# A change to a kernel

A Trainium2 kernel in Tile. Each change is traced through the code before it is run; then its result is given, and at the end why.

## The inputs

From the reference program:

~~~python
D_MODEL = 2048
BATCH = 1
SEQ = 256
DEPTH = 1
RWKV_HEAD_DIM = 64
RWKV_HEADS = (D_MODEL // 2) // RWKV_HEAD_DIM
RWKV_DIM = RWKV_HEADS * RWKV_HEAD_DIM
DECAY_LORA = 64
ICLR_LORA = 64
GATE_LORA = 160
ATTN_HEAD_DIM = 64
ATTN_Q_HEADS = (D_MODEL // 2) // ATTN_HEAD_DIM
ATTN_KV_HEADS = max(1, ATTN_Q_HEADS // 8)
ATTN_GROUP = ATTN_Q_HEADS // ATTN_KV_HEADS
WINDOW = 128
FFN_DIM = 4 * D_MODEL
NORM_EPS = 1e-6
RWKV_GN_EPS = 64e-5
N_BRANCHES = 2
RWKV_COLS = 3 * RWKV_DIM + DECAY_LORA + ICLR_LORA + GATE_LORA
ATTN_Q_COLS = ATTN_Q_HEADS * ATTN_HEAD_DIM
ATTN_KV_COLS = ATTN_KV_HEADS * ATTN_HEAD_DIM
ATTN_COLS = ATTN_Q_COLS + 2 * ATTN_KV_COLS
GATE_COLS = N_BRANCHES * D_MODEL
IN_COLS = RWKV_COLS + ATTN_COLS + GATE_COLS
kernel_name = "hybrid_rwkv7_swa_sink_alibi_block"
_first_inputs = setup_inputs
~~~

The reference program's inputs, by name, type and shape:

~~~text
x: float32 [1, 256, 2048]
c: float32 [1, 2048]
w_ada: float32 [1, 2048, 12288]
b_ada: float32 [1, 12288]
norm1_gain: float32 [1, 2048]
w_in: float32 [1, 2048, 8736]
b_in: float32 [1, 8736]
rwkv_mix: float32 [1, 3360]
rwkv_w0: float32 [1, 1024]
rwkv_w2: float32 [1, 64, 1024]
rwkv_a0: float32 [1, 1024]
rwkv_a2: float32 [1, 64, 1024]
rwkv_g2: float32 [1, 160, 1024]
rwkv_k_k: float32 [1, 1024]
rwkv_k_a: float32 [1, 1024]
rwkv_r_k: float32 [1, 16, 64]
rwkv_ln_w: float32 [1, 1024]
rwkv_ln_b: float32 [1, 1024]
attn_sinks: float32 [1, 16]
w_branch_rwkv: float32 [1, 1024, 2048]
w_branch_attn: float32 [1, 1024, 2048]
w_out: float32 [1, 2048, 2048]
norm2_gain: float32 [1, 2048]
w_up: float32 [1, 2048, 8192]
w_down: float32 [1, 8192, 2048]
final_gain: float32 [2048]
~~~

## The kernel

This version passes the check below. Parts that the changes do not touch are left out, as marked.

~~~python
import math
from contextlib import ExitStack
import numpy as np
import concourse.bass as bass
import concourse.tile as tile
from concourse import mybir
from concourse._compat import with_exitstack
F32 = mybir.dt.float32
F32R = mybir.dt.float32r
AF = mybir.ActivationFunctionType
ALU = mybir.AluOpType
AX = mybir.AxisListType
PSUM = bass.MemoryType.PSUM
P = 128
T = 256
D = 2048
KC = D // P
C = 1024
FFN = 4 * D
HQ = 16
WIN = 128
L = 64
RAWB = 3
NMM = 4
NSUM = 2
NG1 = 2
RATE_BG2 = 0.5
RATE_BG = 0.7
RATE_ADA = 1.0
RATE_ATT = 1.0
RATE_RW = 1.3
WAIT16 = 3
CSPLIT = 0
ASPLIT = 0
SEQ_ATT = 0
PE_SEGS = ()
NCH = T // L
NORM_EPS = 1e-6
GN_EPS = 64e-5
KAPPA = -math.exp(-0.5)
O_R, O_K, O_V, O_WD, O_GD = 0, 1024, 2048, 3072, 3200
O_Q, O_AK, O_GR, O_GA = 3360, 4384, 4640, 6688
K_ID, K_BO, K_MT, K_B2, K_LV, K_DI, K_RS, K_ON, K_I16 = 0, 128, 256, 384, 386, 450, 834, 1094, 1222
K_N = 1478
def _constants():
    k = np.zeros((P, K_N), np.float32)
    p = np.arange(P)
    k[:, K_ID:K_ID + P] = np.eye(P)
    k[:, K_BO:K_BO + P] = (p[:, None] // L) == (p[None, :] // L)
    s = (p % L)[:, None]
    t = np.arange(L)[None, :]
    k[:, K_MT:K_MT + L] = t > s
    k[:, K_MT + L:K_MT + 2 * L] = t >= s
    k[:, K_B2:K_B2 + 2] = (p[:, None] // L) == np.arange(2)[None, :]
    tt_, ss_ = s, t
    k[:, K_LV:K_LV + L] = (tt_ // 32 == ss_ // 32) & ((tt_ // 16) % 2 == 1) & ((ss_ // 16) % 2 == 0)
    k[:, K_I16:K_I16 + 256] = np.eye(16).reshape(1, -1)
    q = p[:, None]
    j = np.arange(P)[None, :]
    far = np.float32(1e30)
    own = np.where(q >= j, q - j, far)
    k[:, K_DI:K_DI + P] = own
    k[:, K_DI + 2 * P:K_DI + 3 * P] = own
    dp = q + WIN - j
    k[:, K_DI + P:K_DI + 2 * P] = np.where((dp >= 0) & (dp < WIN), dp, far)
    rs = np.ones((NCH, L + 1), np.float32)
    rs[:, 0] = 0
    k[:, K_RS:K_RS + NCH * (L + 1)] = rs.reshape(1, -1)
    k[:, K_ON:K_ON + P] = 1.0
    return k
@with_exitstack
def hybrid_block(ctx: ExitStack, tc, x, c, w_ada, b_ada, norm1_gain, w_in, b_in, rwkv_mix, rwkv_w0,
# ... lines 73 to 76 left out
    V, S, G, TE = nc.vector, nc.scalar, nc.gpsimd, nc.tensor
    const = ctx.enter_context(tc.tile_pool(name="const", bufs=1))
    wp = ctx.enter_context(tc.tile_pool(name="wp", bufs=2))
    hp = ctx.enter_context(tc.tile_pool(name="hp", bufs=1))
    mm = ctx.enter_context(tc.tile_pool(name="mm", bufs=NMM, space=PSUM))
    ax = ctx.enter_context(tc.tile_pool(name="ax", bufs=8 - NMM, space=PSUM))
    uid = [0]
    def nm(s):
        uid[0] += 1
        return f"{s}_{uid[0]}"
    def ps_mm():
        return mm.tile([P, 512], F32, tag="mm", name=nm("mm"))
    def ps_ax():
        return ax.tile([P, 512], F32, tag="ax", name=nm("ax"))
    kt = const.tile([P, K_N], F32, name="kt")
    nc.sync.dma_start(kt[:, 0:P], consts[:, 0:P])
    ident = kt[:, K_ID:K_ID + P]
    bones = kt[:, K_BO:K_BO + P]
    ones = kt[:, K_ON:K_ON + P]
    colA = const.tile([P, P], F32, name="colA")
    colB = const.tile([P, 72], F32, name="colB")
    colC = const.tile([P, 96], F32, name="colC")
    cpad = const.tile([P, KC, 32], F32, name="cpad")
    omm = const.tile([P, 27], F32, name="omm")
    bom = const.tile([P, 27], F32, name="bom")
    sc1 = const.tile([P, KC], F32, name="sc1")
    sh1 = const.tile([P, KC], F32, name="sh1")
    sc2 = const.tile([P, KC], F32, name="sc2")
    sh2 = const.tile([P, KC], F32, name="sh2")
    gtc = const.tile([P, 2 * KC], F32, name="gtc")
    kam = const.tile([P, 8], F32, name="kam")
    sinkb = const.tile([P, HQ], F32, name="sinkb")
    A_BR, A_BL, A_BQ, A_BK, A_BG, A_MX, A_ML, A_G1, A_C = 0, 24, 27, 35, 37, 69, 93, 96, 112
    B_W0, B_A0, B_KK, B_KA, B_RK, B_LW, B_LB, B_G2 = 0, 8, 16, 24, 32, 40, 48, 56
    mx_ctx = ExitStack()
    mx = mx_ctx.enter_context(tc.tile_pool(name="mx", bufs=1, reuse_waits="tile"))
    def tl(tag, shape=(T,), bufs=1, dt=F32):
        return mx.tile([P] + list(shape), dt, tag=tag, bufs=bufs, name=nm(tag))
    def ada_tile(seg, part, q):
        t = wp.tile([P, 4, 512], F32, tag="raw", bufs=RAWB, name=nm("ada"))
        nc.sync.dma_start(t[:], w_ada[q * 512:(q + 1) * 512, seg * D + part * 512:seg * D + (part + 1) * 512]
                          .rearrange("(a p) n -> p a n", p=P))
        return t
    rowA = tl("vt", (P,), 2)
    rowB = tl("bt", (P,), 2)
    rowC = tl("kt", (P,), 2)
    rowc = tl("vt", (P,), 2)
    G.memset(rowA[:], 0.0)
    G.memset(cpad[:], 0.0)
    def rows(dst, r0, src, n):
        S.dma_start(dst[r0:r0 + n, :], src.rearrange("(a b) -> a b", b=P))
    nc.sync.dma_start(rowc[0:16, :], c.rearrange("(a b) -> a b", b=P))
    ahead = [ada_tile(1, 0, q) for q in range(RAWB)]
    xt = [tl("tt", (D,), 2) for _ in range(2)]
    for tb in range(2):
        nc.sync.dma_start(xt[tb][:], x[tb * P:(tb + 1) * P, :])
    nc.sync.dma_start(kt[:, P:], consts[:, P:])
    rows(rowA, A_G1, norm1_gain, 16)
    rows(rowC, 0, b_ada, 96)
    rows(rowA, A_BR, b_in[0:3328], 26)
    S.dma_start(rowA[26:27, 0:32], b_in[3328:3360].rearrange("(a b) -> a b", a=1))
    rows(rowA, A_BQ, b_in[O_Q:O_Q + 42 * P], 42)
    rows(rowA, A_MX, rwkv_mix[0:3328], 26)
    S.dma_start(rowA[95:96, 0:32], rwkv_mix[3328:3360].rearrange("(a b) -> a b", a=1))
    for r0, src, n in ((B_W0, rwkv_w0, 8), (B_A0, rwkv_a0, 8), (B_KK, rwkv_k_k, 8),
                       (B_KA, rwkv_k_a, 8), (B_RK, rwkv_r_k, 8), (B_LW, rwkv_ln_w, 8),
                       (B_LB, rwkv_ln_b, 8), (B_G2, norm2_gain, 16)):
        rows(rowB, r0, src, n)
    S.dma_start(sinkb[:], attn_sinks.rearrange("(a b) -> a b", a=1).broadcast_to([P, HQ]))
    pc = ps_ax()
    TE.transpose(pc[:, 0:KC], rowc[0:KC, :], kt[0:KC, K_ID:K_ID + KC])
    S.activation(cpad[:, :, 0], pc[:, 0:KC], AF.Sigmoid)
    V.tensor_tensor(cpad[:, :, 0], cpad[:, :, 0], pc[:, 0:KC], op=ALU.mult)
    for row, colt, n in ((rowA, colA, P), (rowC, colC, 96), (rowB, colB, 72)):
        pa = ps_ax()
        TE.transpose(pa[:, 0:n], row[0:n, :], kt[0:n, K_ID:K_ID + n])
        V.tensor_copy(colt[:], pa[:, 0:n])
    V.tensor_scalar(kam[:], colB[:, B_KA:B_KA + 8], -1.0, 1.0, op0=ALU.mult, op1=ALU.add)
    V.tensor_scalar(omm[:], colA[:, A_MX:A_MX + 27], -1.0, 1.0, op0=ALU.mult, op1=ALU.add)
    V.tensor_tensor(bom[:], omm[:], colA[:, 0:27], op=ALU.mult)
    def ada_sum(acc, n, dst, c0, seg, gain):
        ps = ps_ax()
        for j in range(n):
            TE.matmul(ps[:, j:j + 1], lhsT=acc[:, j * P:(j + 1) * P], rhs=ones[:, 0:1], start=True, stop=True)
        o = dst[:, c0:c0 + n]
        V.tensor_tensor(o, ps[:, 0:n], colC[:, seg * KC + c0:seg * KC + c0 + n], op=ALU.add)
        if gain is not None:
            V.scalar_tensor_tensor(o, in0=o, scalar=1.0, in1=gain[:, c0:c0 + n], op0=ALU.add, op1=ALU.mult)
    def ada_pe(seg, part, dst, gain):
        pg = ps_ax()
        for q in range(4):
            t = ahead.pop(0) if ahead else ada_tile(seg, part, q)
            for a in range(4):
                TE.matmul(pg[32 * a:32 * a + 32, :], lhsT=cpad[:, 4 * q + a, :], rhs=t[:, a, :],
                          start=(q == 0), stop=(q == 3))
            yield
        acc = wp.tile([P, 512], F32, tag="acc", bufs=2, name=nm("acc"))
        S.copy(acc[:], pg[:])
        ada_sum(acc, 4, dst, 4 * part, seg, gain)
    def ada_dve(seg, part, dst, gain):
        acc = wp.tile([P, 512], F32, tag="acc", bufs=2, name=nm("acc"))
# ... lines 178 to 187 left out
        ada_sum(acc, 4, dst, 4 * part, seg, gain)
    def ada_vec(seg, dst, gain=None):
        for part in range(4):
            yield from (ada_pe if seg in PE_SEGS else ada_dve)(seg, part, dst, gain)
    def drain(g):
        for _ in g:
            pass
    def rows_of(dst, wide, cols):
        V.tensor_copy(wide[:], cols.unsqueeze(2).broadcast_to([P, KC, P]))
        for j in range(4):
            ps = ps_ax()
            for i in range(4):
                TE.matmul(ps[:, i * P:(i + 1) * P], lhsT=wide[:, 4 * j + i, :], rhs=ident, start=True, stop=True)
            S.copy(dst[:, j * 512:(j + 1) * 512], ps[:])
# ... lines 202 to 204 left out
    def advance(queue):
        while queue:
            try:
                next(queue[0])
                return
            except StopIteration:
                queue.pop(0)
    def pulse():
        for n, queue in (("bg", bg), ("att", att), ("rw", rw)):
            owed[n] += rate[n]
            while owed[n] >= 1.0:
                owed[n] -= 1.0
                advance(queue)
    def finish(queue):
        while queue:
            advance(queue)
    def split(raw, n, width):
        step = max(1, 1024 // width)
        for a in range(0, n, step):
            m = min(step, n - a)
            hi = wp.tile([P, m, width], F32R, tag="whi", bufs=4, name=nm("whi"))
            lo = wp.tile([P, m, width], F32R, tag="wlo", bufs=4, name=nm("wlo"))
            S.copy(hi[:], raw[:, a:a + m, :])
            V.tensor_tensor(lo[:], raw[:, a:a + m, :], hi[:].bitcast(F32), op=ALU.subtract)
            yield a, m, hi, lo
    def feed(w, k0, nk, cols, blocks, xh, xl, begin, end):
        width = sum(m for _, _, m in blocks)
        raw = wp.tile([P, nk, width], F32, tag="raw", bufs=RAWB, name=nm("raw"))
# ... lines 233 to 247 left out
    def cols_product(w, kblocks, c0, widths, xh, xl):
        ps = ps_mm()
        for k0 in range(0, kblocks, 8):
            feed(w, k0, 8, [(c0, sum(widths))], [(ps, j, m) for j, m in enumerate(widths)], xh, xl, 0, kblocks - 1)
        return ps
    def rows_product(w, kb0, kblocks, c0, uh, ul):
        pss = [ps_mm(), ps_ax()]
        wv = w.rearrange("(kc p) n -> p kc n", p=P)
        for k0 in range(0, kblocks, 4):
            raw = wp.tile([P, 4, 512], F32, tag="raw", bufs=RAWB, name=nm("raw"))
            nc.sync.dma_start(raw[:], wv[:, kb0 + k0:kb0 + k0 + 4, c0:c0 + 512])
            for a, n, hi, lo in split(raw, 4, 512):
                for kk in range(n):
                    k = k0 + a + kk
                    for tb in range(2):
                        sl = slice(tb * P, (tb + 1) * P)
                        for i, (uu, wt) in enumerate(((uh, hi), (uh, lo), (ul, hi))):
                            TE.matmul(pss[tb][:], lhsT=uu(k)[:, sl], rhs=wt[:, kk, :],
                                      start=(k == 0 and i == 0), stop=(k == kblocks - 1 and i == 2))
            pulse()
        return pss
    st_s = tl("m", (20,), 4)
    sq = hp.tile([P, 8, T], F32, tag="hA0", name="sq")[:].rearrange("p a b -> p (a b)")
    xn_ = [tl("ar", (4, T), 2) for _ in range(2)] + [tl(n, (2, T), 2) for n in ("vt", "bt") for _ in range(2)]
    def xnT(k, n=1):
        t, o = (xn_[k // 4], k % 4) if k < 8 else (xn_[2 + (k - 8) // 2], k % 2)
        return t[:, o:o + n, :].rearrange("p a b -> p (a b)")
    def rstd_of(dst, ss, n, eps):
        V.tensor_scalar(dst, ss, 1.0 / n, eps, op0=ALU.mult, op1=ALU.add)
        S.activation(dst, dst, AF.Sqrt)
        V.reciprocal(dst, dst)
    for tb in range(2):
        S.activation(sq, xt[tb][:], AF.Square, accum_out=st_s[:, tb:tb + 1])
    rstd_of(st_s[:, 2:4], st_s[:, 0:2], D, NORM_EPS)
    S.activation(xt[0][:], xt[0][:], AF.Copy, scale=st_s[:, 2:3])
    V.tensor_scalar(xt[1][:], xt[1][:], st_s[:, 3:4], None, op0=ALU.mult)
    for k2 in range(KC // 2):
        ps = ps_ax()
        for i in range(2):
            for tb in range(2):
                k = 2 * k2 + i
                TE.transpose(ps[:, i * T + tb * P:i * T + (tb + 1) * P], xt[tb][:, k * P:(k + 1) * P], ident)
        S.copy(xnT(2 * k2, 2), ps[:])
    def halves(what):
        ts = [[hp.tile([P, 8, T], F32R, tag=f"{n}{i}", name=nm(what)) for i in range(2)] for n in ("hA", "hB")]
        return [(lambda k, t=t: t[k // 8][:, k % 8, :]) for t in ts]
    hA, hB = halves("h")
    def flat(t, g=0):
        return t[:, 2 * g:2 * g + 2, :].rearrange("p a b -> p (a b)")
    def modulated(part):
        gemv = ada_pe if part == 0 else ada_dve
        yield from gemv(1, part, sc1, colA[:, A_G1:A_G1 + KC])
        yield from gemv(0, part, sh1, None)
        for k in range(4 * part, 4 * part + 4):
            t = xnT(k)
            V.tensor_scalar(t, t, sc1[:, k:k + 1], sh1[:, k:k + 1], op0=ALU.mult, op1=ALU.add)
            S.copy(hA(k), t)
            V.tensor_tensor(hB(k), t, hA(k).bitcast(F32), op=ALU.subtract)
    e_l, e_k, e_r, e_v, e_kv, e_q = [ps_mm() for _ in range(NMM)] + [ps_ax() for _ in range(6 - NMM)]
    kept = ((e_l, O_WD, e_kv, O_AK), (e_k, O_K, e_r, O_R), (e_v, O_V, e_q, O_Q))
    q8 = const.tile([P, 8], F32, name="q8")
    V.tensor_scalar(q8[:], colA[:, A_BQ:A_BQ + 8], 0.125, None, op0=ALU.mult)
    grd = tc.dram_tile([16, P, 2 * T], F32, name="grd")
    qd = tc.dram_tile([4, P, 2 * T], F32, name="qd")
    rkvd = tc.dram_tile([6, P, 2 * T], F32, name="rkvd")
# ... lines 313 to 317 left out
    rest = [(t_s1, 0), (t_s1, 1), (t_s2, 0), (t_s2, 1)] + rest
    def shifted(dst, ps, m, j):
        mix, om = colA[0:m, A_MX + j:A_MX + j + 1], omm[0:m, j:j + 1]
        S.activation(dst[:, 1:T], ps[:, 1:T], AF.Identity, bias=colA[0:m, j:j + 1], scale=om)
        S.activation(dst[:, 0:1], ps[:, 0:1], AF.Identity, bias=bom[0:m, j:j + 1], scale=om)
        V.scalar_tensor_tensor(dst[:, 1:T], in0=ps[:, 0:T - 1], scalar=mix, in1=dst[:, 1:T],
                               op0=ALU.mult, op1=ALU.add)
    tw = mx.tile([P, T], F32, name="tw")
    sgd = mx.tile([P, T], F32, name="sgd")
    sgd2 = mx.tile([32, T], F32, name="sgd2")
    HS = [slice(0, L), slice(L, 2 * L)]
    sbd = [[[mx.tile([P, P], F32, name=nm("sbd")) for _ in range(2)] for i in range(2)] for j in range(2)]
    for j in range(2):
        for i in range(2):
            for t in sbd[j][i]:
                G.memset(t[:], 0.0)
    def c4(t):
        return t.rearrange("p (c t) -> p c t", c=NCH)
    def chunk(c):
        return slice(c * L, (c + 1) * L)
    def zipped(gens):
        gens = list(gens)
        while gens:
            for g in list(gens):
                try:
                    next(g)
                except StopIteration:
                    gens.remove(g)
            yield
    yrd = tc.dram_tile([4, P, T], F32, name="yrd")
    yr, spilled = {}, set()
    A_RKV = (("k", 8), ("r", 0), ("v", 16))
    def prep(ss, st, scr):
# ... lines 351 to 355 left out
        for i in range(2):
            b = 2 * ss + i
            kT, rT, vT = [st["in"][:, n, i, :] for n in range(3)]
            p4 = tl("p4", (4 * T + NCH,), 2)
            aT, eN, kk = [p4[:, o * T:(o + 1) * T] for o in range(3)]
            eP = p4[:, 3 * T:].rearrange("p (c t) -> p c t", c=NCH)
            def col(o):
                return colB[:, o + b:o + b + 1]
            lw = tl("lw", (P,), 2)
            cl = slice(b * P, (b + 1) * P)
            nc.sync.dma_start(lw[0:L, :], rwkv_w2[:, cl])
            nc.sync.dma_start(lw[L:P, :], rwkv_a2[:, cl])
            p1 = ps_ax()
            TE.matmul(p1[:, 0:T], lhsT=lw[0:L, :], rhs=tw[0:L, :], start=True, stop=True)
            p2 = ps_ax()
            TE.matmul(p2[:, 0:T], lhsT=lw[L:P, :], rhs=tw[L:P, :], start=True, stop=True)
            G.memset(eP[:, :, 0:1], 0.0)
            S.activation(eP[:, :, 1:], c4(p1[:, 0:T]), AF.Sigmoid, bias=col(B_W0), scale=1.0)
            S.activation(aT, p2[:, 0:T], AF.Sigmoid, bias=col(B_A0), scale=1.0)
            yield
            S.activation(kk, kT, AF.Square, scale=col(B_KK))
            pn = ps_ax()
            for tb in range(2):
                TE.matmul(pn[:, 2 * tb:2 * tb + 2], lhsT=kk[:, tb * P:(tb + 1) * P], rhs=kt[:, K_B2:K_B2 + 2],
                          start=True, stop=True)
            rn = tl("rn", (4,), 2)
            V.tensor_scalar(rn[:], pn[:, 0:4], 1e-24, None, op0=ALU.max)
            S.activation(rn[:], rn[:], AF.Sqrt)
            V.reciprocal(rn[:], rn[:])
            rx = tl("yn", (4, L), 2)
            S.copy(rx[:], rn[:].unsqueeze(2).broadcast_to([P, 4, L]))
            cs = tl("cs", (NCH, L + 1), 2)
            V.tensor_tensor_scan(cs[:].rearrange("p c t -> p (c t)"), data0=kt[:, K_RS:K_RS + NCH * (L + 1)],
                                 data1=p4[:, 3 * T:], initial=0.0,
                                 op0=ALU.mult, op1=ALU.add)
            gi = g4[:, i, :]
            V.tensor_copy(gi[:, 0:NCH], cs[:, :, 32])
            V.tensor_tensor(cs[:], cs[:], gi[:, 0:NCH].unsqueeze(2).broadcast_to([P, NCH, L + 1]), op=ALU.subtract)
            S.activation(eP, cs[:], AF.Exp, scale=KAPPA)
            S.activation(c4(eN), cs[:, :, 1:], AF.Exp, scale=-KAPPA)
            V.tensor_tensor(gi[:, 4:7], cs[:, 0:3, L], gi[:, 1:4], op=ALU.add)
            S.activation(gi[:, 4:7], gi[:, 4:7], AF.Exp, scale=KAPPA)
            yield
            pn = ps_ax()
            for tb in range(2):
                TE.matmul(pn[:, tb * P:(tb + 1) * P],
                          lhsT=rx[:, 2 * tb:2 * tb + 2, :].rearrange("p a b -> p (a b)"), rhs=ident,
                          start=True, stop=True)
            V.scalar_tensor_tensor(kk, in0=kT, scalar=col(B_KK), in1=pn[:, 0:T], op0=ALU.mult, op1=ALU.mult)
            km = tl("km", (T,), 2)
            S.activation(km[:], aT, AF.Identity, bias=kam[:, b:b + 1], scale=col(B_KA))
            V.tensor_tensor(km[:], km[:], kT, op=ALU.mult)
            V.tensor_tensor(ar[:, i, :, 0, :], c4(kk), eP[:, :, 0:L], op=ALU.mult)
            bn = tl("cs", (T,), 2)
            V.scalar_tensor_tensor(bn[:], in0=kk, scalar=-1.0, in1=aT, op0=ALU.mult, op1=ALU.mult)
            V.tensor_tensor(bn[:], bn[:], eN, op=ALU.mult)
            ke = eN
            V.tensor_tensor(ke, km[:], eN, op=ALU.mult)
            V.tensor_tensor(ar[:, i, :, 1, :], c4(rT), eP[:, :, 1:], op=ALU.mult)
            V.scalar_tensor_tensor(km[:], in0=rT, scalar=col(B_RK), in1=km[:], op0=ALU.mult, op1=ALU.mult)
            yield
            while "sums" not in spilled:
                print("wait sums")
                yield
            if i == 0:
                st["tt"] = tt = tl("tt", (8, 2, P), 2)
            mt = kt[:, K_MT:K_MT + P].rearrange("p (o n) -> p o n", o=1).broadcast_to([P, NCH, P])
            for h in range(2):
                pT = ps_ax()
                for c in range(NCH):
                    cp, p = c // 2, c % 2
                    a2 = ar[HS[h], i, c].rearrange("p a b -> p (a b)")
# ... lines 428 to 477 left out
        for _ in range(WAIT16):
            yield
    U8 = range(8)
    def levels(st, dd):
        tt = st["tt"]
        W = dd[:, 8:12].rearrange("p a x n -> p (a x) n")
# ... lines 484 to 491 left out
        for x_ in range(2):
# ... lines 493 to 516 left out
    def chain(j, st, dd):
# ... lines 518 to 520 left out
        for c in range(NCH):
            cp, p = c // 2, c % 2
            R = HS[p]
# ... lines 524 to 545 left out
            for i in range(2):
# ... lines 547 to 572 left out
                if c:
                    TE.matmul(pR[R, 320:320 + P], lhsT=ar[:, i, c, 1, :], rhs=Sm[:], start=False,
                              stop=True, skip_group_check=True)
                S.copy(y[R, i, cp, :], pR[R, 320:320 + P])
            yield
    def norm(ss, st):
        y = st["y"][:].rearrange("p i c n -> p i (c n)")
        for i in range(2):
            b = 2 * ss + i
            bs = tl("bs", (NCH, 6), 2)
            mv = tl("mv", (NCH, 2), 2)
            for c in range(NCH):
                V.bn_stats(bs[:, c, :], y[:, i, chunk(c)])
                V.bn_aggr(mv[:, c, :], bs[:, c, :])
            rd = tl("rd", (NCH,), 2)
            V.tensor_scalar(rd[:], mv[:, :, 1], GN_EPS, None, op0=ALU.add)
            S.activation(rd[:], rd[:], AF.Sqrt)
            V.reciprocal(rd[:], rd[:])
            for c in range(NCH):
                V.tensor_scalar(y[:, i, chunk(c)], y[:, i, chunk(c)], mv[:, c, 0:1], rd[:, c:c + 1],
                                op0=ALU.subtract, op1=ALU.mult)
            lg = tl("lg", (2, P), 2)
            cl = slice(b * P, (b + 1) * P)
            nc.sync.dma_start(lg[:, 0, :], rwkv_g2[0:P, cl])
            nc.sync.dma_start(lg[0:32, 1, :], rwkv_g2[P:P + 32, cl])
            yield
            pF = ps_ax()
            for cp in range(2):
                TE.transpose(pF[:, cp * P:(cp + 1) * P], y[:, i, cp * P:(cp + 1) * P], ident)
            TE.matmul(pF[:, T:], lhsT=lg[:, 0, :], rhs=sgd[:], start=True, stop=False)
            TE.matmul(pF[:, T:], lhsT=lg[0:32, 1, :], rhs=sgd2[:], start=False, stop=True)
            yo = tl("yn", (T,), 2)
            S.activation(yo[:], pF[:, 0:T], AF.Identity, bias=colB[:, B_LB + b:B_LB + b + 1],
# ... lines 606 to 613 left out
    def split_y(b, yo):
        S.copy(yr["hi"][:, b, :], yo)
        V.tensor_tensor(yr["lo"][:, b, :], yo, yr["hi"][:, b, :].bitcast(F32), op=ALU.subtract)
    def rwkv(in0, in1):
        inp, last = [in0, in1], []
        for ss in (0, 2):
# ... lines 620 to 644 left out
    kd = mx.tile([P, 2, T], F32, name="kd")
    vtok = mx.tile([P, 2, P], F32, name="vtok")
    yad = tc.dram_tile([8, P, T], F32, name="yad")
    def attention(qb, qT):
# ... lines 649 to 663 left out
        def m2(i):
            return m[:, 4 * i:4 * i + 4].rearrange("p (o h) -> p o h", o=2)
        V.tensor_tensor(m2(0), m2(0), sk, op=ALU.max)
        V.tensor_scalar(m[:, 4:8], m[:, 0:4], -1.0, None, op0=ALU.mult)
        V.tensor_tensor(m2(2), sk, m2(0), op=ALU.subtract)
# ... lines 669 to 703 left out
        yield
    def pair(q2, qT=None):
        if qT is None:
            qT = tl("qa", (2, T), 2)
            nc.sync.dma_start(flat(qT), qd[q2])
        two = [attention(2 * q2 + i, qT[:, i]) for i in range(2)]
        if SEQ_ATT:
            for g in two:
                yield from g
        else:
            yield from zipped(two)
    def begin_heads():
        shifted(tw, e_l[:, 0:T], P, 24)
        S.activation(tw[0:L, :], tw[0:L, :], AF.Tanh)
        shifted(sgd, e_l[:, T:2 * T], P, 25)
        S.activation(sgd[:], sgd[:], AF.Sigmoid)
        in0, in1 = [tl("in", (3, 2, T), 2) for _ in range(2)]
        for n, ((_, a_b), e) in enumerate(zip(A_RKV, (e_k, e_r, e_v))):
            for i in range(2):
                shifted(in0[:, n, i, :], e[:, i * T:(i + 1) * T], P, a_b + i)
        for n, (_, a_b) in enumerate(A_RKV):
# ... lines 725 to 728 left out
    def begin_attention():
        kvf = tl("sT", (2, T), 2)
        for i in range(2):
            S.activation(kvf[:, i, :], e_kv[:, i * T:(i + 1) * T], AF.Identity,
                         bias=colA[:, A_BK + i:A_BK + i + 1], scale=1.0)
        q0 = tl("qa", (2, T), 2)
        for i in range(2):
            S.activation(q0[:, i, :], e_q[:, i * T:(i + 1) * T], AF.Identity, bias=q8[:, i:i + 1], scale=0.125)
        for kv in range(2):
            for hh in range(2):
                G.tensor_copy(kd[HS[hh], kv, :], kvf[HS[kv], 0, :])
        ps = ps_ax()
        for kb in range(2):
            TE.transpose(ps[:, kb * P:(kb + 1) * P], kvf[:, 1, kb * P:(kb + 1) * P], ident)
        S.copy(vtok[:].rearrange("p a b -> p (a b)"), ps[:, 0:2 * P])
        for q2 in range(4):
            att.append(pair(q2, q0 if q2 == 0 else None))
    drain(modulated(0))
    def gate_out(g, t, src):
        for i in range(2):
            bc = A_BG + 2 * g + i
            S.activation(t[:, i, :], src[:, i * T:(i + 1) * T], AF.Sigmoid, bias=colA[:, bc:bc + 1], scale=1.0)
        nc.sync.dma_start(grd[g], flat(t))
    for part in range(4):
        k0 = 4 * part
        if part < 3:
            bg.append(modulated(part + 1))
            rate["bg"] = RATE_ADA
        for p0, c0, p1, c1 in kept:
            feed(w_in, k0, 4, [(c0, 256), (c1, 256)], [(p, j, P) for p in (p0, p1) for j in range(2)],
                 hA, hB, 0, KC - 1)
        for g2 in range(0, len(sums), 2):
            two = sums[g2:g2 + 2]
            ps = [ps_ax() for _ in two]
            feed(w_in, k0, 4, [(c, 256) for _, c in two], [(p, j, P) for p in ps for j in range(2)],
                 hA, hB, k0, k0 + 3)
# ... lines 765 to 790 left out
    def gates(g):
        ps = cols_product(w_in, KC, O_GR + g * 256, [P, P], hA, hB)
        gate_out(g, tl("gr", (2, T), 3), ps)
    def keyed(ss):
        for n, (_, a_b) in enumerate(A_RKV):
            ps = cols_product(w_in, KC, (O_K, O_R, O_V)[n] + ss * 256, [P, P], hA, hB)
            t = tl("gr", (2, T), 3)
            for i in range(2):
                shifted(t[:, i, :], ps[:, i * T:(i + 1) * T], P, a_b + 2 * ss + i)
            nc.sync.dma_start(rkvd[3 * (ss - 2) + n], flat(t))
            spilled.add((ss, n))
    spilled.add("sums")
    rate["bg"] = RATE_BG
    left = list(range(NSUM, 16))
# ... lines 805 to 807 left out
    keyed(3)
    ps = cols_product(w_in, KC, O_WD + 256, [32], hA, hB)
    shifted(sgd2, ps[0:32, 0:T], 32, 26)
    S.activation(sgd2[:], sgd2[:], AF.Sigmoid)
    for g in left[NG1:]:
        gates(g)
    print("att left", len(att))
    finish(att)
    yh, yl = halves("ya")
    for q2 in range(4):
        t = tl("qa", (2, T), 2)
        nc.sync.dma_start(t[:], yad[2 * q2:2 * q2 + 2].rearrange("b p t -> p b t"))
        for i in range(2):
            S.copy(yh(2 * q2 + i), t[:, i, :])
            V.tensor_tensor(yl(2 * q2 + i), t[:, i, :], yh(2 * q2 + i).bitcast(F32), op=ALU.subtract)
    for g in range(8):
        t = tl("gr", (2, T), 3)
        nc.sync.dma_start(flat(t), grd[8 + g])
        ps = cols_product(w_branch_attn, 8, g * 256, [P, P], yh, yl)
        V.tensor_tensor(flat(t), ps[:], flat(t), op=ALU.mult)
        nc.sync.dma_start(mad[g], flat(t))
    rate["bg"] = RATE_BG2
    print("rw left", len(rw))
# ... lines 831 to 833 left out
    for g in range(8):
        t = tl("gr", (2, T), 3)
        nc.sync.dma_start(flat(t), grd[g])
        ma = tl("sT", (2, T), 2)
        nc.sync.dma_start(flat(ma), mad[g])
        ps = cols_product(w_branch_rwkv, 8, g * 256, [P, P], yh, yl)
        o = flat(t)
        V.tensor_tensor(o, ps[:], o, op=ALU.mult)
        V.tensor_tensor(o, o, flat(ma), op=ALU.add)
        for i in range(2):
            k = 2 * g + i
            S.copy(mhi(k), t[:, i, :])
            V.tensor_tensor(mlo(k), t[:, i, :], mhi(k).bitcast(F32), op=ALU.subtract)
    mx_ctx.close()
    ml = ctx.enter_context(tc.tile_pool(name="ml", bufs=1, reuse_waits="tile"))
    x1 = ml.tile([P, 2, D], F32, name="x1")
    for tb in range(2):
        nc.sync.dma_start(x1[:, tb, :], x[tb * P:(tb + 1) * P, :])
    acc = ml.tile([P, 2, D], F32, name="accd")
    x1T = ml.tile([P, KC, T], F32, tag="ug", bufs=2, name="x1T")
    wide = ml.tile([P, KC, P], F32, tag="fg", name="wide1")
    gt1 = ml.tile([P, D], F32, tag="gt", name="gt1")
    rows_of(gt1, wide, gtc[:, 0:KC])
    ss2 = ml.tile([P, 16], F32, name="ss2")
    for cg in range(4):
        pss = rows_product(w_out, 0, KC, cg * 512, mhi, mlo)
        print('bg left', len(bg)) if cg == 3 else None
        cs_ = slice(cg * 512, (cg + 1) * 512)
        for tb in range(2):
            t = ml.tile([P, 512], F32, tag="tt", bufs=2, name=nm("tt"))
            V.tensor_tensor(t[:], pss[tb][:], gt1[:, cs_], op=ALU.mult)
            V.tensor_tensor(x1[:, tb, cs_], x1[:, tb, cs_], t[:], op=ALU.add)
            S.activation(t[:], x1[:, tb, cs_], AF.Square, accum_out=ss2[:, tb * 4 + cg:tb * 4 + cg + 1])
        for k2 in range(2):
            ps = ps_ax()
            for i in range(2):
                k = cg * 4 + k2 * 2 + i
                for tb in range(2):
                    TE.transpose(ps[:, i * T + tb * P:i * T + (tb + 1) * P], x1[:, tb, k * P:(k + 1) * P], ident)
            k = cg * 4 + k2 * 2
            S.copy(x1T[:, k:k + 2, :].rearrange("p a b -> p (a b)"), ps[:])
    finish(bg)
    V.tensor_reduce(ss2[:, 8:10], ss2[:, 0:8].rearrange("p (a b) -> p a b", a=2), axis=AX.X, op=ALU.add)
    rstd_of(ss2[:, 10:12], ss2[:, 8:10], D, NORM_EPS)
    rb = ml.tile([P, 2, P], F32, name="rb")
    S.copy(rb[:], ss2[:, 10:12].unsqueeze(2).broadcast_to([P, 2, P]))
    ps = ps_ax()
    for tb in range(2):
        TE.matmul(ps[:, tb * P:(tb + 1) * P], lhsT=rb[:, tb, :], rhs=ident, start=True, stop=True)
    rbc = ml.tile([P, T], F32, name="rbc")
    S.copy(rbc[:], ps[:, 0:T])
    hA, hB = halves("h2")
    for k in range(KC):
        V.scalar_tensor_tensor(x1T[:, k, :], in0=x1T[:, k, :], scalar=sc2[:, k:k + 1], in1=rbc[:],
                               op0=ALU.mult, op1=ALU.mult)
        S.activation(hA(k), x1T[:, k, :], AF.Identity, bias=sh2[:, k:k + 1], scale=1.0)
        V.scalar_tensor_tensor(hB(k), in0=x1T[:, k, :], scalar=sh2[:, k:k + 1],
                               in1=hA(k).bitcast(F32), op0=ALU.add, op1=ALU.subtract)
    bg.append(ada_vec(5, gtc[:, KC:]))
    rate['bg'] = 0.4
    NG = 8
    def up(g):
        u = ml.tile([P, 2, 8, T], F32R, tag="ug", bufs=2, name=nm("u"))
        for c2 in range(4):
            ps = cols_product(w_up, KC, g * 1024 + c2 * 256, [P, P], hA, hB)
            t = ml.tile([P, 512], F32, tag="tt", bufs=2, name=nm("tt"))
            uh = u[:, 0, 2 * c2:2 * c2 + 2, :].rearrange("p a b -> p (a b)")
            ul = u[:, 1, 2 * c2:2 * c2 + 2, :].rearrange("p a b -> p (a b)")
            S.activation(t[:], ps[:], AF.Relu)
            V.tensor_tensor(t[:], t[:], t[:], op=ALU.mult)
            S.copy(uh, t[:])
            V.tensor_tensor(ul, t[:], uh.bitcast(F32), op=ALU.subtract)
        return u
    def down(g, u):
        for cg in range(4):
            cs_ = slice(cg * 512, (cg + 1) * 512)
            pss = rows_product(w_down, g * 8, 8, cg * 512, *[(lambda k, a=a: u[:, a, k, :]) for a in range(2)])
            for tb in range(2):
                if g == 0:
                    S.copy(acc[:, tb, cs_], pss[tb][:])
                else:
                    V.tensor_tensor(acc[:, tb, cs_], acc[:, tb, cs_], pss[tb][:], op=ALU.add)
                if g == NG - 1:
                    o = acc[:, tb, cs_]
                    V.tensor_tensor(o, o, gt2[:, cs_], op=ALU.mult)
                    V.tensor_tensor(o, o, x1[:, tb, cs_], op=ALU.add)
                    t = ml.tile([P, 512], F32, tag="tt", bufs=2, name=nm("tt"))
                    S.activation(t[:], o, AF.Square, accum_out=ss2[:, tb * 4 + cg:tb * 4 + cg + 1])
                    V.tensor_tensor(o, o, fg[:, cs_], op=ALU.mult)
    prev = up(0)
    for g in range(NG):
        nxt = up(g + 1) if g + 1 < NG else None
        if g == NG - 2:
            finish(bg)
            wide = ml.tile([P, KC, P], F32, tag="fg", name="wide2")
            gt2 = ml.tile([P, D], F32, tag="gt", name="gt2")
            rows_of(gt2, wide, gtc[:, KC:])
            fg = ml.tile([P, D], F32, tag="fg", name="fg")
            nc.sync.dma_start(fg[:], final_gain.rearrange("(a b) -> a b", a=1).broadcast_to([P, D]))
        down(g, prev)
        prev = nxt
    V.tensor_reduce(ss2[:, 8:10], ss2[:, 0:8].rearrange("p (a b) -> p a b", a=2), axis=AX.X, op=ALU.add)
    rstd_of(ss2[:, 12:14], ss2[:, 8:10], D, NORM_EPS)
    for tb in range(2):
        for hf in range(2):
            cs_ = slice(hf * 1024, (hf + 1) * 1024)
            if hf:
                S.activation(acc[:, tb, cs_], acc[:, tb, cs_], AF.Copy, scale=ss2[:, 12 + tb:13 + tb])
            else:
                V.tensor_scalar(acc[:, tb, cs_], acc[:, tb, cs_], ss2[:, 12 + tb:13 + tb], None, op0=ALU.mult)
            nc.sync.dma_start(out[tb * P:(tb + 1) * P, cs_], acc[:, tb, cs_])
_INS = ['x', 'c', 'w_ada', 'b_ada', 'norm1_gain', 'w_in', 'b_in', 'rwkv_mix', 'rwkv_w0', 'rwkv_w2',
        'rwkv_a0', 'rwkv_a2', 'rwkv_g2', 'rwkv_k_k', 'rwkv_k_a', 'rwkv_r_k', 'rwkv_ln_w', 'rwkv_ln_b',
        'attn_sinks', 'w_branch_rwkv', 'w_branch_attn', 'w_out', 'norm2_gain', 'w_up', 'w_down',
        'final_gain']
def kernel(**inputs):
# ... lines 950 to 953 left out
    for name in _INS:
# ... lines 955 to 961 left out
        args.append(nc.dram_tensor(f"in_{name}_dram", a.shape, mybir.dt.from_np(a.dtype), kind="ExternalInput").ap())
    k = _constants()
    arrays["consts_dram"] = k
    args.append(nc.dram_tensor("consts_dram", k.shape, F32, kind="ExternalInput").ap())
    args.append(nc.dram_tensor("out_0_dram", (T, D), F32, kind="ExternalOutput").ap())
# ... lines 967 to 971 left out
~~~

## The check

Each version is built for the chip and then run in the instruction-level simulator with its race detector on. The run must end, and the outputs must be finite and agree with the reference within bounds. A version can fail by a data race, a semaphore race, a deadlock, NaN or inf, wrong values, a read of memory that it has not written, or a refusal by the build. The simulator fills memory that was never written with NaN and refuses most reads of bytes that still belong to an earlier tile. Tile gives a tile its slot at its first write; tiles of one tag take their slots in the order in which the code first writes them, while other ready work may be reordered; a deadlock over slots is found when the kernel is built.

## Change 1, to the kernel above

~~~diff
--- before.py
+++ after.py
@@ -7,6 +7,7 @@
 from concourse._compat import with_exitstack
 F32 = mybir.dt.float32
 F32R = mybir.dt.float32r
+I32 = mybir.dt.int32
 AF = mybir.ActivationFunctionType
 ALU = mybir.AluOpType
 AX = mybir.AxisListType
@@ -28,6 +29,7 @@
 RATE_BG = 0.7
 RATE_ADA = 1.0
 RATE_ATT = 1.0
+NFIRST = 7
 RATE_RW = 1.3
 WAIT16 = 3
 CSPLIT = 0
@@ -40,7 +42,7 @@
 KAPPA = -math.exp(-0.5)
 O_R, O_K, O_V, O_WD, O_GD = 0, 1024, 2048, 3072, 3200
 O_Q, O_AK, O_GR, O_GA = 3360, 4384, 4640, 6688
-K_ID, K_BO, K_MT, K_B2, K_LV, K_DI, K_RS, K_ON, K_I16 = 0, 128, 256, 384, 386, 450, 834, 1094, 1222
+K_ID, K_ON, K_BO, K_MT, K_B2, K_LV, K_DI, K_RS, K_I16 = 0, 128, 256, 384, 512, 514, 578, 962, 1222
 K_N = 1478
 def _constants():
     k = np.zeros((P, K_N), np.float32)
@@ -89,13 +91,13 @@
     def ps_ax():
         return ax.tile([P, 512], F32, tag="ax", name=nm("ax"))
     kt = const.tile([P, K_N], F32, name="kt")
-    nc.sync.dma_start(kt[:, 0:P], consts[:, 0:P])
+    nc.sync.dma_start(kt[:, 0:2 * P], consts[:, 0:2 * P])
     ident = kt[:, K_ID:K_ID + P]
     bones = kt[:, K_BO:K_BO + P]
     ones = kt[:, K_ON:K_ON + P]
     colA = const.tile([P, P], F32, name="colA")
     colB = const.tile([P, 72], F32, name="colB")
-    colC = const.tile([P, 96], F32, name="colC")
+    colC = const.tile([P, 112], F32, name="colC")
     cpad = const.tile([P, KC, 32], F32, name="cpad")
     omm = const.tile([P, 27], F32, name="omm")
     bom = const.tile([P, 27], F32, name="bom")
@@ -124,36 +126,29 @@
     G.memset(rowA[:], 0.0)
     G.memset(cpad[:], 0.0)
     def rows(dst, r0, src, n):
-        S.dma_start(dst[r0:r0 + n, :], src.rearrange("(a b) -> a b", b=P))
+        G.dma_start(dst[r0:r0 + n, :], src.rearrange("(a b) -> a b", b=P))
     nc.sync.dma_start(rowc[0:16, :], c.rearrange("(a b) -> a b", b=P))
     ahead = [ada_tile(1, 0, q) for q in range(RAWB)]
     xt = [tl("tt", (D,), 2) for _ in range(2)]
     for tb in range(2):
         nc.sync.dma_start(xt[tb][:], x[tb * P:(tb + 1) * P, :])
-    nc.sync.dma_start(kt[:, P:], consts[:, P:])
-    rows(rowA, A_G1, norm1_gain, 16)
     rows(rowC, 0, b_ada, 96)
+    rows(rowC, 96, norm1_gain, 16)
     rows(rowA, A_BR, b_in[0:3328], 26)
-    S.dma_start(rowA[26:27, 0:32], b_in[3328:3360].rearrange("(a b) -> a b", a=1))
+    G.dma_start(rowA[26:27, 0:32], b_in[3328:3360].rearrange("(a b) -> a b", a=1))
     rows(rowA, A_BQ, b_in[O_Q:O_Q + 42 * P], 42)
     rows(rowA, A_MX, rwkv_mix[0:3328], 26)
-    S.dma_start(rowA[95:96, 0:32], rwkv_mix[3328:3360].rearrange("(a b) -> a b", a=1))
+    G.dma_start(rowA[95:96, 0:32], rwkv_mix[3328:3360].rearrange("(a b) -> a b", a=1))
     for r0, src, n in ((B_W0, rwkv_w0, 8), (B_A0, rwkv_a0, 8), (B_KK, rwkv_k_k, 8),
                        (B_KA, rwkv_k_a, 8), (B_RK, rwkv_r_k, 8), (B_LW, rwkv_ln_w, 8),
                        (B_LB, rwkv_ln_b, 8), (B_G2, norm2_gain, 16)):
         rows(rowB, r0, src, n)
-    S.dma_start(sinkb[:], attn_sinks.rearrange("(a b) -> a b", a=1).broadcast_to([P, HQ]))
+    G.dma_start(sinkb[:], attn_sinks.rearrange("(a b) -> a b", a=1).broadcast_to([P, HQ]))
     pc = ps_ax()
     TE.transpose(pc[:, 0:KC], rowc[0:KC, :], kt[0:KC, K_ID:K_ID + KC])
-    S.activation(cpad[:, :, 0], pc[:, 0:KC], AF.Sigmoid)
+    S.activation(cpad[:, :, 0], pc[:, 0:KC], AF.Tanh, scale=0.5)
+    V.tensor_scalar(cpad[:, :, 0], cpad[:, :, 0], 1.0, 0.5, op0=ALU.add, op1=ALU.mult)
     V.tensor_tensor(cpad[:, :, 0], cpad[:, :, 0], pc[:, 0:KC], op=ALU.mult)
-    for row, colt, n in ((rowA, colA, P), (rowC, colC, 96), (rowB, colB, 72)):
-        pa = ps_ax()
-        TE.transpose(pa[:, 0:n], row[0:n, :], kt[0:n, K_ID:K_ID + n])
-        V.tensor_copy(colt[:], pa[:, 0:n])
-    V.tensor_scalar(kam[:], colB[:, B_KA:B_KA + 8], -1.0, 1.0, op0=ALU.mult, op1=ALU.add)
-    V.tensor_scalar(omm[:], colA[:, A_MX:A_MX + 27], -1.0, 1.0, op0=ALU.mult, op1=ALU.add)
-    V.tensor_tensor(bom[:], omm[:], colA[:, 0:27], op=ALU.mult)
     def ada_sum(acc, n, dst, c0, seg, gain):
         ps = ps_ax()
         for j in range(n):
@@ -272,13 +267,36 @@
     def xnT(k, n=1):
         t, o = (xn_[k // 4], k % 4) if k < 8 else (xn_[2 + (k - 8) // 2], k % 2)
         return t[:, o:o + n, :].rearrange("p a b -> p (a b)")
-    def rstd_of(dst, ss, n, eps):
-        V.tensor_scalar(dst, ss, 1.0 / n, eps, op0=ALU.mult, op1=ALU.add)
-        S.activation(dst, dst, AF.Sqrt)
-        V.reciprocal(dst, dst)
+    def rsqrt(y, x_, t, steps=3):
+        V.tensor_scalar(t.bitcast(I32), x_.bitcast(I32), 1, None, op0=ALU.arith_shift_right)
+        V.tensor_scalar(y.bitcast(I32), t.bitcast(I32), -1, 0x5f3759df, op0=ALU.mult, op1=ALU.add)
+        for _ in range(steps):
+            V.tensor_tensor(t, y, y, op=ALU.mult)
+            V.scalar_tensor_tensor(t, in0=t, scalar=-0.5, in1=x_, op0=ALU.mult, op1=ALU.mult)
+            V.scalar_tensor_tensor(y, in0=t, scalar=1.5, in1=y, op0=ALU.add, op1=ALU.mult)
+    def rstd_of(dst, ss, n, eps, t):
+        V.tensor_scalar(ss, ss, 1.0 / n, eps, op0=ALU.mult, op1=ALU.add)
+        rsqrt(dst, ss, t)
+    def modulated(part):
+        gemv = ada_pe if part == 0 else ada_dve
+        yield from gemv(1, part, sc1, colC[:, 96:96 + KC])
+        yield from gemv(0, part, sh1, None)
+        for k in range(4 * part, 4 * part + 4):
+            t = xnT(k)
+            V.tensor_scalar(t, t, sc1[:, k:k + 1], sh1[:, k:k + 1], op0=ALU.mult, op1=ALU.add)
+            S.copy(hA(k), t)
+            V.tensor_tensor(hB(k), t, hA(k).bitcast(F32), op=ALU.subtract)
+    first = modulated(0)
+    for _ in range(3):
+        next(first)
+    pa = ps_ax()
+    TE.transpose(pa[:, 0:112], rowC[0:112, :], kt[0:112, K_ID:K_ID + 112])
+    V.tensor_copy(colC[:], pa[:, 0:112])
+    for _ in range(NFIRST - 3):
+        next(first)
     for tb in range(2):
         S.activation(sq, xt[tb][:], AF.Square, accum_out=st_s[:, tb:tb + 1])
-    rstd_of(st_s[:, 2:4], st_s[:, 0:2], D, NORM_EPS)
+    rstd_of(st_s[:, 2:4], st_s[:, 0:2], D, NORM_EPS, st_s[:, 4:6])
     S.activation(xt[0][:], xt[0][:], AF.Copy, scale=st_s[:, 2:3])
     V.tensor_scalar(xt[1][:], xt[1][:], st_s[:, 3:4], None, op0=ALU.mult)
     for k2 in range(KC // 2):
@@ -294,19 +312,9 @@
     hA, hB = halves("h")
     def flat(t, g=0):
         return t[:, 2 * g:2 * g + 2, :].rearrange("p a b -> p (a b)")
-    def modulated(part):
-        gemv = ada_pe if part == 0 else ada_dve
-        yield from gemv(1, part, sc1, colA[:, A_G1:A_G1 + KC])
-        yield from gemv(0, part, sh1, None)
-        for k in range(4 * part, 4 * part + 4):
-            t = xnT(k)
-            V.tensor_scalar(t, t, sc1[:, k:k + 1], sh1[:, k:k + 1], op0=ALU.mult, op1=ALU.add)
-            S.copy(hA(k), t)
-            V.tensor_tensor(hB(k), t, hA(k).bitcast(F32), op=ALU.subtract)
     e_l, e_k, e_r, e_v, e_kv, e_q = [ps_mm() for _ in range(NMM)] + [ps_ax() for _ in range(6 - NMM)]
     kept = ((e_l, O_WD, e_kv, O_AK), (e_k, O_K, e_r, O_R), (e_v, O_V, e_q, O_Q))
     q8 = const.tile([P, 8], F32, name="q8")
-    V.tensor_scalar(q8[:], colA[:, A_BQ:A_BQ + 8], 0.125, None, op0=ALU.mult)
     grd = tc.dram_tile([16, P, 2 * T], F32, name="grd")
     qd = tc.dram_tile([4, P, 2 * T], F32, name="qd")
     rkvd = tc.dram_tile([6, P, 2 * T], F32, name="rkvd")
@@ -370,20 +378,20 @@
             p2 = ps_ax()
             TE.matmul(p2[:, 0:T], lhsT=lw[L:P, :], rhs=tw[L:P, :], start=True, stop=True)
             G.memset(eP[:, :, 0:1], 0.0)
-            S.activation(eP[:, :, 1:], c4(p1[:, 0:T]), AF.Sigmoid, bias=col(B_W0), scale=1.0)
-            S.activation(aT, p2[:, 0:T], AF.Sigmoid, bias=col(B_A0), scale=1.0)
+            S.activation(eP[:, :, 1:], c4(p1[:, 0:T]), AF.Tanh, bias=col(B_W0), scale=0.5)
+            V.tensor_scalar(eP[:, :, 1:], eP[:, :, 1:], 1.0, 0.5, op0=ALU.add, op1=ALU.mult)
+            S.activation(aT, p2[:, 0:T], AF.Tanh, bias=col(B_A0), scale=0.5)
             yield
             S.activation(kk, kT, AF.Square, scale=col(B_KK))
             pn = ps_ax()
             for tb in range(2):
                 TE.matmul(pn[:, 2 * tb:2 * tb + 2], lhsT=kk[:, tb * P:(tb + 1) * P], rhs=kt[:, K_B2:K_B2 + 2],
                           start=True, stop=True)
-            rn = tl("rn", (4,), 2)
-            V.tensor_scalar(rn[:], pn[:, 0:4], 1e-24, None, op0=ALU.max)
-            S.activation(rn[:], rn[:], AF.Sqrt)
-            V.reciprocal(rn[:], rn[:])
+            rn = tl("rn", (12,), 2)
+            V.tensor_scalar(rn[:, 4:8], pn[:, 0:4], 1e-24, None, op0=ALU.max)
+            rsqrt(rn[:, 0:4], rn[:, 4:8], rn[:, 8:12])
             rx = tl("yn", (4, L), 2)
-            S.copy(rx[:], rn[:].unsqueeze(2).broadcast_to([P, 4, L]))
+            S.copy(rx[:], rn[:, 0:4].unsqueeze(2).broadcast_to([P, 4, L]))
             cs = tl("cs", (NCH, L + 1), 2)
             V.tensor_tensor_scan(cs[:].rearrange("p c t -> p (c t)"), data0=kt[:, K_RS:K_RS + NCH * (L + 1)],
                                  data1=p4[:, 3 * T:], initial=0.0,
@@ -407,8 +415,8 @@
             V.tensor_tensor(km[:], km[:], kT, op=ALU.mult)
             V.tensor_tensor(ar[:, i, :, 0, :], c4(kk), eP[:, :, 0:L], op=ALU.mult)
             bn = tl("cs", (T,), 2)
-            V.scalar_tensor_tensor(bn[:], in0=kk, scalar=-1.0, in1=aT, op0=ALU.mult, op1=ALU.mult)
-            V.tensor_tensor(bn[:], bn[:], eN, op=ALU.mult)
+            V.scalar_tensor_tensor(bn[:], in0=aT, scalar=1.0, in1=kk, op0=ALU.add, op1=ALU.mult)
+            V.scalar_tensor_tensor(bn[:], in0=bn[:], scalar=-0.5, in1=eN, op0=ALU.mult, op1=ALU.mult)
             ke = eN
             V.tensor_tensor(ke, km[:], eN, op=ALU.mult)
             V.tensor_tensor(ar[:, i, :, 1, :], c4(rT), eP[:, :, 1:], op=ALU.mult)
@@ -584,10 +592,9 @@
             for c in range(NCH):
                 V.bn_stats(bs[:, c, :], y[:, i, chunk(c)])
                 V.bn_aggr(mv[:, c, :], bs[:, c, :])
-            rd = tl("rd", (NCH,), 2)
-            V.tensor_scalar(rd[:], mv[:, :, 1], GN_EPS, None, op0=ALU.add)
-            S.activation(rd[:], rd[:], AF.Sqrt)
-            V.reciprocal(rd[:], rd[:])
+            rd = tl("rd", (3 * NCH,), 2)
+            V.tensor_scalar(rd[:, 4:8], mv[:, :, 1], GN_EPS, None, op0=ALU.add)
+            rsqrt(rd[:, 0:4], rd[:, 4:8], rd[:, 8:12])
             for c in range(NCH):
                 V.tensor_scalar(y[:, i, chunk(c)], y[:, i, chunk(c)], mv[:, c, 0:1], rd[:, c:c + 1],
                                 op0=ALU.subtract, op1=ALU.mult)
@@ -716,7 +723,8 @@
         shifted(tw, e_l[:, 0:T], P, 24)
         S.activation(tw[0:L, :], tw[0:L, :], AF.Tanh)
         shifted(sgd, e_l[:, T:2 * T], P, 25)
-        S.activation(sgd[:], sgd[:], AF.Sigmoid)
+        S.activation(sgd[:], sgd[:], AF.Tanh, scale=0.5)
+        V.tensor_scalar(sgd[:], sgd[:], 1.0, 0.5, op0=ALU.add, op1=ALU.mult)
         in0, in1 = [tl("in", (3, 2, T), 2) for _ in range(2)]
         for n, ((_, a_b), e) in enumerate(zip(A_RKV, (e_k, e_r, e_v))):
             for i in range(2):
@@ -743,11 +751,24 @@
         S.copy(vtok[:].rearrange("p a b -> p (a b)"), ps[:, 0:2 * P])
         for q2 in range(4):
             att.append(pair(q2, q0 if q2 == 0 else None))
-    drain(modulated(0))
+    drain(first)
+    nc.sync.dma_start(kt[:, 2 * P:], consts[:, 2 * P:])
+    for row, colt, n in ((rowA, colA, P), (rowB, colB, 72)):
+        pa = ps_ax()
+        TE.transpose(pa[:, 0:n], row[0:n, :], kt[0:n, K_ID:K_ID + n])
+        V.tensor_copy(colt[:], pa[:, 0:n])
+    bgh = const.tile([P, 32], F32, name="bgh")
+    V.tensor_scalar(bgh[:], colA[:, A_BG:A_BG + 32], 0.5, None, op0=ALU.mult)
+    V.tensor_scalar(colB[:, B_W0:B_W0 + 16], colB[:, B_W0:B_W0 + 16], 0.5, None, op0=ALU.mult)
+    V.tensor_scalar(colB[:, B_KA:B_KA + 8], colB[:, B_KA:B_KA + 8], 0.5, None, op0=ALU.mult)
+    V.tensor_scalar(kam[:], colB[:, B_KA:B_KA + 8], -1.0, 1.0, op0=ALU.mult, op1=ALU.add)
+    V.tensor_scalar(omm[:], colA[:, A_MX:A_MX + 27], -1.0, 1.0, op0=ALU.mult, op1=ALU.add)
+    V.tensor_tensor(bom[:], omm[:], colA[:, 0:27], op=ALU.mult)
+    V.tensor_scalar(q8[:], colA[:, A_BQ:A_BQ + 8], 0.125, None, op0=ALU.mult)
     def gate_out(g, t, src):
         for i in range(2):
-            bc = A_BG + 2 * g + i
-            S.activation(t[:, i, :], src[:, i * T:(i + 1) * T], AF.Sigmoid, bias=colA[:, bc:bc + 1], scale=1.0)
+            bc = 2 * g + i
+            S.activation(t[:, i, :], src[:, i * T:(i + 1) * T], AF.Tanh, bias=bgh[:, bc:bc + 1], scale=0.5)
         nc.sync.dma_start(grd[g], flat(t))
     for part in range(4):
         k0 = 4 * part
@@ -808,7 +829,8 @@
     keyed(3)
     ps = cols_product(w_in, KC, O_WD + 256, [32], hA, hB)
     shifted(sgd2, ps[0:32, 0:T], 32, 26)
-    S.activation(sgd2[:], sgd2[:], AF.Sigmoid)
+    S.activation(sgd2[:], sgd2[:], AF.Tanh, scale=0.5)
+    V.tensor_scalar(sgd2[:], sgd2[:], 1.0, 0.5, op0=ALU.add, op1=ALU.mult)
     for g in left[NG1:]:
         gates(g)
     print("att left", len(att))
@@ -824,7 +846,7 @@
         t = tl("gr", (2, T), 3)
         nc.sync.dma_start(flat(t), grd[8 + g])
         ps = cols_product(w_branch_attn, 8, g * 256, [P, P], yh, yl)
-        V.tensor_tensor(flat(t), ps[:], flat(t), op=ALU.mult)
+        V.scalar_tensor_tensor(flat(t), in0=flat(t), scalar=1.0, in1=ps[:], op0=ALU.add, op1=ALU.mult)
         nc.sync.dma_start(mad[g], flat(t))
     rate["bg"] = RATE_BG2
     print("rw left", len(rw))
@@ -838,7 +860,7 @@
         nc.sync.dma_start(flat(ma), mad[g])
         ps = cols_product(w_branch_rwkv, 8, g * 256, [P, P], yh, yl)
         o = flat(t)
-        V.tensor_tensor(o, ps[:], o, op=ALU.mult)
+        V.scalar_tensor_tensor(o, in0=o, scalar=1.0, in1=ps[:], op0=ALU.add, op1=ALU.mult)
         V.tensor_tensor(o, o, flat(ma), op=ALU.add)
         for i in range(2):
             k = 2 * g + i
@@ -853,6 +875,7 @@
     x1T = ml.tile([P, KC, T], F32, tag="ug", bufs=2, name="x1T")
     wide = ml.tile([P, KC, P], F32, tag="fg", name="wide1")
     gt1 = ml.tile([P, D], F32, tag="gt", name="gt1")
+    V.tensor_scalar(gtc[:, 0:KC], gtc[:, 0:KC], 0.5, None, op0=ALU.mult)
     rows_of(gt1, wide, gtc[:, 0:KC])
     ss2 = ml.tile([P, 16], F32, name="ss2")
     for cg in range(4):
@@ -874,7 +897,7 @@
             S.copy(x1T[:, k:k + 2, :].rearrange("p a b -> p (a b)"), ps[:])
     finish(bg)
     V.tensor_reduce(ss2[:, 8:10], ss2[:, 0:8].rearrange("p (a b) -> p a b", a=2), axis=AX.X, op=ALU.add)
-    rstd_of(ss2[:, 10:12], ss2[:, 8:10], D, NORM_EPS)
+    rstd_of(ss2[:, 10:12], ss2[:, 8:10], D, NORM_EPS, ss2[:, 14:16])
     rb = ml.tile([P, 2, P], F32, name="rb")
     S.copy(rb[:], ss2[:, 10:12].unsqueeze(2).broadcast_to([P, 2, P]))
     ps = ps_ax()
@@ -933,7 +956,7 @@
         down(g, prev)
         prev = nxt
     V.tensor_reduce(ss2[:, 8:10], ss2[:, 0:8].rearrange("p (a b) -> p a b", a=2), axis=AX.X, op=ALU.add)
-    rstd_of(ss2[:, 12:14], ss2[:, 8:10], D, NORM_EPS)
+    rstd_of(ss2[:, 12:14], ss2[:, 8:10], D, NORM_EPS, ss2[:, 14:16])
     for tb in range(2):
         for hf in range(2):
             cs_ = slice(hf * 1024, (hf + 1) * 1024)
~~~

### Trace

1. Hunks, in order.
 - Adds `I32` and `NFIRST = 7`.
 - Constants reordered; the first `kt` DMA covers 256 columns. `colC` becomes 112 wide.
 - Parameter rows move from ACT's queue to `G.dma_start`; `norm1_gain` goes to `rowC` rows 96-111.
 - The conditioning Sigmoid becomes Tanh; the transposes of `rowA`, `rowC`, `rowB` leave the prologue.
 - Adds `rsqrt`; `rstd_of` takes scratch. `modulated` moves up and is stepped 3 + 4 times, with the `rowC` transpose between.
 - `prep`: Tanh forms, `rn` 12 wide, new `bn`. `norm`: `rd` 12 wide. `sgd`, `sgd2` by Tanh.
 - After `drain(first)`: the rest of `kt`, `rowA`/`rowB` transposes, `bgh`, halved `colB`, `kam`, `omm`, `bom`, `q8`.
 - Gates hold tanh; products use (t+1); `gtc[:, 0:KC]` is halved.
 - Two later `rstd_of` calls get `ss2[:, 14:16]`.

2. Constant map. Widths: ID 0-127, ON 128-255, BO 256-383, MT 384-511, B2 512-513, LV 514-577, DI 578-961 (384), RS 962-1221 (4*65 = 260), I16 1222-1477. The total is 1478 = `K_N`, with no overlap. Before `kt[:, 2 * P:]` is loaded, the printed readers are `ident`, `ones`, `kt[0:KC, K_ID:K_ID + KC]` and `kt[0:112, K_ID:K_ID + 112]`, all inside columns 0-255. Closed.

3. Row contents. `rowC` rows 0-95 come from `b_ada` and 96-111 from `norm1_gain`, so all 112 transposed rows are written. `rowA` rows 96-111 lose their DMA, but `G.memset(rowA[:], 0.0)` covers them. `rowB` has 7*8 + 16 = 72 rows. No unwritten byte is transposed.

4. Generator steps. `ada_pe` yields after each of four q.
 - Nexts 1-3: segment 1, q = 0, 1, 2, using the three `ahead` tiles. Then `colC` is written.
 - Next 4: q = 3. Next 5: `ada_sum`, reading `colC` bias and gain, then segment 0 q = 0. Nexts 6, 7: q = 1, 2.
 - `drain(first)`: q = 3, the sum into `sh1`, then k = 0..3 with `xnT`, `hA`, `hB`.
 `hA` is a closure name bound by `halves("h")` before the drain, and `xnT` is filled by then. `colC` precedes its first read. Closed.

5. Can the half-finished PSUM group starve tag "ax" (4 slots)? The segment-0 `pg` is live during the eight `k2` tiles, leaving three slots. Slots come from a free pool, as `e_kv` and `e_q` also require when they stay live among many `ps_ax` tiles. The group's matmuls go to its own bank, so other tiles' start flags do not clear it. This alone does not block.

6. Row slots are tighter. Tag "vt" has 2 slots: `rowA` and `rowc`. Tag "bt" has 2, one taken by `rowB`. `xn_[2], xn_[3]` use vt and `xn_[4], xn_[5]` use bt. `rowA` and `rowB` are now transposed after `drain(first)`, later than the `S.copy(xnT(2 * k2, 2), ps[:])` loop.
 - k2 = 0..3 fill the two "ar" tiles; k2 = 4 takes `rowc`'s slot, free after the `pc` transpose.
 - k2 = 5 needs the slot of `rowA`, whose reader is later in code. k2 = 6 takes the free bt slot; k2 = 7 needs `rowB`'s.
 Question: is there a cycle? Blocked copies hold the PSUM tiles of k2 = 5 and 7. With `pg` that is three of four.

7. Following that to the end: `drain(first)` needs the q = 3 matmuls (raw slot and `pg`, neither blocked), the `acc` copy, then one ax tile for `ada_sum`: the fourth slot, or `pg`'s. The modulation of k = 0..3 touches only `xn_[0]`, already written. `hA0` waits for `sq`, used only by the two Squares. The `rowA` transpose then needs one ax slot, which is available, and reads only DMA data, memset data and `kt`. It frees vt, k2 = 5 proceeds, and `rowB` likewise frees bt. The dependency graph is acyclic. It does require the scheduler to pass the blocked ACT copies with later ready ACT work (the k2 = 6 copy and `acc`), which the stated rule permits. Strictly in-order ACT scheduling would lock, so this remains the main risk.

8. `rsqrt`. The shift is on I32 views of SBUF columns, a raw-bit operation. The second operation computes `-t + 0x5f3759df` in fp32; the Trainium skill's VectorE page says integers are exact only below 2^24. The bit pattern thus rounds by around a hundred units, a relative change near 1e-5 in a seed already a few percent off. Three Newton steps bring roughly 3e-2 to 2e-3, 5e-6, then fp32 noise. At x = 1e-24, y is about 1e12 and y*y 1e24, with no overflow. `y` and `t` are written before being read, and x is separate. Closed.

9. Scratch widths. `st_s` is 20 wide, using 4:6; `ss2` is 16 wide, using 14:16; `rn` and `rd` use 0:4, 4:8, 8:12 of 12. `rstd_of` scales `ss` in place; `ss2[:, 8:10]` is rewritten by `tensor_reduce` before its second use.

10. Tanh algebra in `prep`. sigmoid(z + b) = (tanh(z/2 + b/2) + 1)/2, and `colB[:, B_W0:B_W0 + 16]` covers both w0 and a0, halved. `eP` is restored by (t+1)*0.5. `aT` stays tanh: `km` needs 1 - ka + ka(t+1)/2 = (1 - ka/2) + (ka/2)t, which `kam` after halving and the halved scale give. `bn` becomes -0.5(t+1)*kk*eN. Correct. `prep`'s left-out lines cannot be checked for another use of `aT`.

11. Gates. `bgh` column 2g+i, at most 31, matches `A_BG + 2 * g + i`. Both branch products use (t+1)*ps, giving twice the mixture; `gtc[:, 0:KC]` is halved just before `rows_of(gt1, ...)`, and the sum enters `x1` only through `gt1`. The later `gtc[:, KC:]` is untouched. In `scalar_tensor_tensor` only `in1=ps[:]` is in PSUM, so the one-PSUM-input rule holds.

12. Queues. The row loads and the `sinkb` broadcast are same-dtype DMAs from GpSimd into SBUF, allowed by the Trainium skill's DMA page; dependencies on the memsets are tracked by the framework. Growth in SBUF is a few hundred bytes; the total cannot be formed.

13. Weighing: values, writers and widths agree. The riskiest point is the vt slot for `xn_[3]`, closed by the later `TE.transpose(pa[:, 0:n], row[0:n, :], ...)`, which depends on nothing blocked and still finds a PSUM slot. A build deadlock is the leading alternative. The forecast is a pass.

Verdict before the run: it passes the check (chance of passing: 71 in 100).

### Result

The version passed the check.

## Why change 1 passed

A near version read memory that it had not written, or went out of bounds:

~~~text
RuntimeError: Attempt to read data for sbuf tensor colC_74 (id: 9) accessed memory that's uninitialized
~~~

From that version to this one:

~~~diff
--- before.py
+++ after.py
@@ -288,9 +288,11 @@
             V.tensor_tensor(hB(k), t, hA(k).bitcast(F32), op=ALU.subtract)
     first = modulated(0)
-    for _ in range(NFIRST):
+    for _ in range(3):
         next(first)
     pa = ps_ax()
     TE.transpose(pa[:, 0:112], rowC[0:112, :], kt[0:112, K_ID:K_ID + 112])
     V.tensor_copy(colC[:], pa[:, 0:112])
+    for _ in range(NFIRST - 3):
+        next(first)
     for tb in range(2):
         S.activation(sq, xt[tb][:], AF.Square, accum_out=st_s[:, tb:tb + 1])
~~~

The place that could most easily break is the first read of `colC`, because `first` is a generator stepped by hand.

`ada_pe` yields once per `q`. Nexts 1 to 4 issue the four segment-1 matmul rounds. Next 5 resumes after the loop and traces `ada_sum(acc, 4, dst, 4 * part, seg, gain)`. That call reads `colC[:, seg * KC + c0:seg * KC + c0 + n]` as bias and `colC[:, 96:96 + KC]` as gain.

Here `for _ in range(3)` stops two nexts short of that read. The `rowC` transpose and `V.tensor_copy(colC[:], pa[:, 0:112])` come next, and `range(NFIRST - 3)` then runs nexts 4 to 7. Rows 0 to 95 (`b_ada`) and 96 to 111 (`norm1_gain`) fill all 112 transposed rows.

The near version ran all seven nexts before that copy, so next 5 read `colC` before any write. Its message, "sbuf tensor colC_74 ... uninitialized", names the tensor; the `V.tensor_tensor` in `ada_sum` that adds the bias is the likely reader.

The deciding rule comes from the language and the framework: a generator's body is traced when it is stepped, and dependencies follow traced accesses. A writer traced later cannot serve an earlier read. The original kernel wrote `colC` in the prologue, before any generator ran.

The trace in hindsight. Step 4 decided it: it counted the nexts, placed the `colC` read at next 5 and the write after next 3. The near version's message confirms that this order matters.

Step 13 instead ranked the "vt" slot for `xn_[3]` as riskiest. Steps 6 and 7 counted that correctly: `rowA` holds one of two slots until its transpose after `drain(first)`. The pass settles the doubt over a build deadlock; the scheduler's exact order is not printed.

The rounding of the `rsqrt` seed in step 8 is settled only to the check's bounds, in the simulator. Step 10 left open any other use of `aT` in the left-out lines of `prep`; the pass shows no fault there. A chip run: not run.

To carry over. When a setup write is moved between hand-stepped `next()` calls of a generator, count which call traces the first read of that tile, including the code after the generator's last yield in a loop, and check that the write is traced before it.
